# A change to a kernel

A Trainium2 kernel in Tile. Each change is traced through the code before it is run; then its result is given, and at the end why.

## The inputs

From the reference program:

~~~python
D_MODEL = 1024
BATCH = 1
SEQ = 256
DEPTH = 1
CHUNK = 64
D_A = D_MODEL
CONV_A_WIDTH = 31
D_B = D_MODEL
CONV_B_WIDTH = 3
D_C = D_MODEL
POOL_WINDOWS = (2, 4, 8, 16)
N_POOL_GROUPS = len(POOL_WINDOWS)
GROUP_C = D_C // N_POOL_GROUPS
N_BRANCHES = 3
IN_COLS = 2 * D_A + 3 * D_B + D_C + N_BRANCHES * D_MODEL
N_EXPERTS = 16
N_EXPERT_GROUPS = 4
EXPERTS_PER_GROUP = N_EXPERTS // N_EXPERT_GROUPS
TOP_K = 2
D_EXPERT = D_MODEL // 2
LN_EPS = 1e-5
DEEPNORM_ALPHA = (2 * DEPTH) ** 0.25
DEEPNORM_BETA = (8 * DEPTH) ** -0.25
kernel_name = "hybrid_conv_pool_gated_moe_trunk"
_drawn_inputs = setup_inputs
def setup_inputs(seed: int = 0) -> dict:
    key = jax.random.key(seed)
    ks = jax.random.split(key, 24)
    f32 = jnp.float32
    def nrm(k, shape, scale):
        return jax.random.normal(k, shape, f32) * scale
    L = DEPTH
    return {
        "x": nrm(ks[0], (BATCH, SEQ, D_MODEL), 1.0),
        "w_in": nrm(ks[1], (L, D_MODEL, IN_COLS), D_MODEL ** -0.5),
        "b_in": nrm(ks[2], (L, IN_COLS), 0.01),
        "conv_a_w": nrm(ks[3], (L, CONV_A_WIDTH, D_A), CONV_A_WIDTH ** -0.5),
        "conv_a_b": nrm(ks[4], (L, D_A), 0.01),
        "ln_a_g": 1.0 + nrm(ks[5], (L, D_A), 0.01),
        "ln_a_b": nrm(ks[6], (L, D_A), 0.01),
        "w_a_out": nrm(ks[7], (L, D_A, D_MODEL), D_A ** -0.5 * DEEPNORM_BETA),
        "conv_b_w": nrm(ks[8], (L, CONV_B_WIDTH, D_B), CONV_B_WIDTH ** -0.5),
        "w_b_out": nrm(ks[9], (L, D_B, D_MODEL), D_B ** -0.5 * DEEPNORM_BETA),
        "w_c_group": nrm(ks[10], (L, N_POOL_GROUPS, GROUP_C, GROUP_C), GROUP_C ** -0.5 * DEEPNORM_BETA),
        "c_scale": 1.0 + nrm(ks[11], (L, D_C), 0.01),
        "w_o": nrm(ks[12], (L, D_MODEL, D_MODEL), D_MODEL ** -0.5 * DEEPNORM_BETA),
        "b_o": nrm(ks[13], (L, D_MODEL), 0.01),
        "ln1_g": 1.0 + nrm(ks[14], (L, D_MODEL), 0.01),
        "ln1_b": nrm(ks[15], (L, D_MODEL), 0.01),
        "w_router": nrm(ks[16], (D_MODEL, N_EXPERTS), D_MODEL ** -0.5),
        "b_router": nrm(ks[17], (N_EXPERTS,), 0.01),
        "w_exp_gate": nrm(ks[18], (L, N_EXPERTS, D_MODEL, D_EXPERT), D_MODEL ** -0.5),
        "w_exp_up": nrm(ks[19], (L, N_EXPERTS, D_MODEL, D_EXPERT), D_MODEL ** -0.5),
        "w_exp_down": nrm(ks[20], (L, N_EXPERTS, D_EXPERT, D_MODEL), D_EXPERT ** -0.5 * DEEPNORM_BETA),
        "ln2_g": 1.0 + nrm(ks[21], (L, D_MODEL), 0.01),
        "ln2_b": nrm(ks[22], (L, D_MODEL), 0.01),
    }
def setup_inputs(seed=0):
    import zlib
    import numpy as np
    out = dict(_drawn_inputs(seed))
    spreads = {}
    factors = {'b_in': 4.28,
     'conv_a_b': 4.279,
     'ln_a_g': 8.0,
     'ln_a_b': 8.0,
     'c_scale': 8.0,
     'b_o': 3.445,
     'ln1_g': 3.01,
     'ln2_g': 5.504,
     'ln2_b': 5.652}
    for name, (base, spread) in spreads.items():
        noise = np.random.default_rng([zlib.crc32(name.encode()), seed]).standard_normal(out[name].shape)
        drawn = base * np.exp(spread * noise) if base else spread * noise
        out[name] = __import__('jax').numpy.asarray(drawn.astype(out[name].dtype))
    for name, factor in factors.items():
        out[name] = (out[name] * factor).astype(out[name].dtype)
    return out
~~~

## The kernel

This version passes the check below.

~~~python
from contextlib import ExitStack
import numpy as np
import concourse.bass as bass
import concourse.tile as tile
from concourse import mybir
from concourse._compat import with_exitstack
F32 = mybir.dt.float32
F32R = mybir.dt.float32r
BF = mybir.dt.bfloat16
I32 = mybir.dt.int32
AF = mybir.ActivationFunctionType
OP = mybir.AluOpType
AX = mybir.AxisListType
PSUM = bass.MemoryType.PSUM
T = 256
D = 1024
KT = 8
NE = 16
F = 512
CAP = 64
TAPS = 31
WIN = (2, 4, 8, 16)
ALPHA = 2.0 ** 0.25
EPS = 1e-5
PB, PCW, PCB, PLG, PLB, PBW, PCS, PRT = 0, 72, 320, 328, 336, 344, 368, 376
NPAR = 504
MIX = ([("A", i) for i in range(8)] + [("C", g) for g in range(4)]
       + [c for p in range(4) for c in (("X", 2 * p), ("X", 2 * p + 1), ("B", p))]
       + [("WC", 0)]
       + [c for p in range(4) for c in (("G1", p), ("G2", p), ("WB", p))]
       + [("G0", p) for p in range(4)]
       + [("WA", 0), ("WA", 1), ("WO", 0), ("WA", 2), ("WA", 3), ("WO", 1), ("WO", 2), ("WO", 3)])
EXP = []
for _e in range(NE + 1):
    if _e < NE:
        EXP += [("EG", _e, 0), ("EG", _e, 1), ("EU", _e, 0), ("EU", _e, 1)]
    if _e > 0:
        EXP += [("ED", _e - 1, 0), ("ED", _e - 1, 1)]
CHUNKS = MIX + EXP
NM = len(MIX)
def layout(i):
    w_in, wa, wb, wo = i["w_in"][0], i["w_a_out"][0], i["w_b_out"][0], i["w_o"][0]
    wc, eg, eu, ed = i["w_c_group"][0], i["w_exp_gate"][0], i["w_exp_up"][0], i["w_exp_down"][0]
    def cols(w, *starts):
        return np.stack([w[:, s:s + 128].reshape(KT, 128, 128).transpose(1, 0, 2) for s in starts], 1)
    def chunk(c):
        k, n = c[0], c[1]
        if k == "A":
            return cols(w_in, 128 * n, 1024 + 128 * n)
        if k == "C":
            return cols(w_in, 5120 + 256 * n, 5248 + 256 * n)
        if k == "X":
            return cols(w_in, 3072 + 128 * n, 4096 + 128 * n)
        if k == "B":
            return cols(w_in, 2048 + 256 * n, 2176 + 256 * n)
        if k in ("G0", "G1", "G2"):
            s = 6144 + 1024 * int(k[1]) + 256 * n
            return cols(w_in, s, s + 128)
        if k == "WA":
            return cols(wa, 256 * n, 256 * n + 128)
        if k == "WB":
            return cols(wb, 256 * n, 256 * n + 128)
        if k == "WC":
            return wc.reshape(4, 2, 128, 2, 128).transpose(2, 0, 3, 1, 4)
        if k == "WO":
            return wo[256 * n:256 * n + 256].reshape(2, 128, D).transpose(1, 0, 2)
        if k == "EG" or k == "EU":
            return (eg if k == "EG" else eu)[n][512 * c[2]:512 * c[2] + 512].reshape(4, 128, F).transpose(1, 0, 2)
        return ed[n][:, 512 * c[2]:512 * c[2] + 512].reshape(4, 128, 512).transpose(1, 0, 2)
    w = np.empty((len(CHUNKS), 128, 2048), np.float32)
    for j, c in enumerate(CHUNKS):
        w[j] = chunk(c).reshape(128, 2048)
    x = i["x"][0]
    par = np.concatenate(
        [i["b_in"][0].reshape(72, 128).T,
         i["conv_a_w"][0].reshape(TAPS, 8, 128).transpose(2, 1, 0).reshape(128, 8 * TAPS),
         i["conv_a_b"][0].reshape(8, 128).T, i["ln_a_g"][0].reshape(8, 128).T, i["ln_a_b"][0].reshape(8, 128).T,
         i["conv_b_w"][0].reshape(3, 8, 128).transpose(2, 1, 0).reshape(128, 24),
         i["c_scale"][0].reshape(8, 128).T,
         i["w_router"].reshape(8, 128, 16).transpose(1, 0, 2).reshape(128, 128)], 1)
    rows = np.concatenate([i["b_o"][0], i["ln1_g"][0], i["ln1_b"][0], i["ln2_g"][0], i["ln2_b"][0],
                           i["b_router"]])[None]
    a = {"w": w, "xt": x.T.reshape(KT, 128, T).transpose(1, 0, 2), "x": x, "par": par, "rows": rows}
    return {k: np.ascontiguousarray(np.asarray(v, np.float32)) for k, v in a.items()}
OUTS = {"out": (T, D)}
@with_exitstack
def body(ctx, tc, w, xt, x, par, rows, out, dbg=None):
    nc = tc.nc
    V, S, G, PE = nc.vector, nc.scalar, nc.gpsimd, nc.tensor
    const = ctx.enter_context(tc.tile_pool(name="const", bufs=1))
    big = ctx.enter_context(tc.tile_pool(name="big", bufs=1))
    tmp = ctx.enter_context(tc.tile_pool(name="tmp", bufs=1))
    ps = ctx.enter_context(tc.tile_pool(name="ps", bufs=1, space=PSUM))
    ctx.enter_context(tc.manual_schedule())
    nm = [0]
    def slot(tag, shape, dt=F32):
        nm[0] += 1
        return big.tile(shape, dt, name=f"{tag}_{nm[0]}", tag=tag)
    def t2k(shape, dt=F32, tag="t2k", bufs=7):
        nm[0] += 1
        return tmp.tile(shape, dt, name=f"{tag}_{nm[0]}", tag=tag, bufs=bufs)
    def bank(tag="pj", shape=(128, 2, 256)):
        nm[0] += 1
        return ps.tile(list(shape), F32, name=f"{tag}_{nm[0]}", tag=tag, bufs=4)
    raw, HI, LO, tags = {}, {}, {}, {}
    free, nxt, hold = [], [0], [0]
    def give(*names):
        free.extend(names)
        while len(free) > hold[0] and nxt[0] < len(CHUNKS):
            j = nxt[0]
            tags[j] = free.pop(0)
            raw[j] = slot(tags[j], [128, 2048])
            if j < 1:
                nc.sync.dma_start(raw[j][:, :1024], w[j, :, :1024])
                nc.sync.dma_start(raw[j][:, 1024:], w[j, :, 1024:])
            else:
                nc.sync.dma_start(raw[j], w[j])
            nxt[0] += 1
    def convert(j, cut):
        if j >= len(CHUNKS):
            return
        r = raw.pop(j)
        h = HI[j] = slot(f"H{j % 3}", [128, 2048], F32R)
        l = LO[j] = slot(f"L{j % 3}", [128, 2048], F32R)
        for a in (0, 1024):
            S.activation(h[:, a:a + 1024], r[:, a:a + 1024], AF.Copy)
        if cut:
            G.tensor_tensor(l[:, :cut], r[:, :cut], h[:, :cut].bitcast(F32), op=OP.subtract)
        if cut < 2048:
            V.tensor_tensor(l[:, cut:], r[:, cut:], h[:, cut:].bitcast(F32), op=OP.subtract)
        give(tags[j])
    XF = slot("YH", [128, KT, T])
    nc.sync.dma_start(XF[:, :4], xt[:, :4])
    P = const.tile([128, NPAR], F32, name="par")
    nc.scalar.dma_start(P, par)
    def col(base, i):
        return P[:, base + i:base + i + 1]
    give("R0")
    nc.sync.dma_start(XF[:, 4:], xt[:, 4:])
    give("R1", "R2", "R3", "R4")
    jp = const.tile([128, 128], I32, name="jp")
    G.iota(jp, pattern=[[1, 128]], base=0, channel_multiplier=-1)
    ident = const.tile([128, 128], F32, name="ident")
    V.tensor_scalar(ident, jp, 0.0, None, op0=OP.is_equal)
    ones = const.tile([128, 128], F32, name="ones")
    G.memset(ones, 1.0 / D)
    epsc = const.tile([128, 1], F32, name="epsc")
    G.memset(epsc, EPS)
    mhalf = const.tile([128, 1], F32, name="mhalf")
    G.memset(mhalf, -0.5)
    tri = const.tile([128, 128], BF, name="tri")
    V.tensor_scalar(tri, jp, 0.0, None, op0=OP.is_ge)
    oneb = const.tile([128, 128], BF, name="oneb")
    G.memset(oneb, 1.0)
    slotn = const.tile([128, CAP], F32, name="slotn")
    G.iota(slotn, pattern=[[1, CAP]], base=1, channel_multiplier=0, allow_small_or_imprecise_dtypes=True)
    g4 = const.tile([128, 8], F32, name="g4")
    G.iota(g4[:, :4], pattern=[[-1, 4]], base=4, channel_multiplier=0, allow_small_or_imprecise_dtypes=True)
    G.iota(g4[:, 4:], pattern=[[1, 4]], base=0, channel_multiplier=0, allow_small_or_imprecise_dtypes=True)
    rc = const.tile([128, 4, 16], F32, name="rc")
    G.iota(rc[:, 0], pattern=[[1, 16]], base=1, channel_multiplier=0, allow_small_or_imprecise_dtypes=True)
    V.reciprocal(rc[:, 3], rc[:, 0])
    for g in range(4):
        V.tensor_scalar(rc[:, g], rc[:, 3], float(WIN[g]), None, op0=OP.mult)
    UB = []
    for n in range(2):
        u = const.tile([128, 2 + T], F32, name=f"ub{n}")
        G.memset(u[:, :2], 0.0)
        UB.append(u)
    UP = slot("UP", [128, KT, T + TAPS - 1])
    G.memset(UP[:, :, :TAPS - 1], 0.0)
    CP = slot("M", [128, 4, 2, 15 + T])
    G.memset(CP[:, :, :, :15], 0.0)
    XH, XL = slot("XH", [128, KT, T], F32R), slot("XL", [128, KT, T], F32R)
    def halves(dh, dl, src, eng):
        S.activation(dh, src, AF.Copy)
        eng.tensor_tensor(dl, src, dh.bitcast(F32), op=OP.subtract)
    h0, l0 = HI[0], LO[0] = slot("H0", [128, 2048], F32R), slot("L0", [128, 2048], F32R)
    halves(XH[:, :4], XL[:, :4], XF[:, :4], V)
    halves(h0[:, :1024], l0[:, :1024], raw[0][:, :1024], G)
    halves(XH[:, 4:], XL[:, 4:], XF[:, 4:], V)
    halves(h0[:, 1024:], l0[:, 1024:], raw[0][:, 1024:], V)
    raw.pop(0)
    give(tags[0])
    convert(1, 1024)
    AC = slot("AC", [128, KT, T])
    later = {"V": [], "G": []}
    def put(eng, cost, f):
        later[eng].append((cost, f))
    def drain(eng, budget):
        while later[eng] and budget > 0.2:
            cost, f = later[eng].pop(0)
            budget -= cost
            f()
    def proj(j, ah, al, nk=KT, js=2, k0=0):
        p = bank()
        h, l = HI.pop(j), LO.pop(j)
        for c in range(js):
            n = 0
            for k in range(nk):
                o = (c * nk + k) * 128
                for m in (ah, al):
                    PE.matmul(p[:, c], h[:, o:o + 128], m[:, k0 + k], start=(n == 0), stop=False)
                    n += 1
            for k in range(nk):
                o = (c * nk + k) * 128
                n += 1
                PE.matmul(p[:, c], l[:, o:o + 128], ah[:, k0 + k], start=False, stop=(n == 3 * nk))
        return p
    ssum = [None]
    CA = {}
    def conv_tap(i, k):
        src = UP[:, i, k:k + T]
        wk = P[:, PCW + i * TAPS + k:PCW + i * TAPS + k + 1]
        if k == 0:
            CA[i] = bank("z", (128, T))
            V.tensor_scalar(CA[i], src, wk, col(PCB, i), op0=OP.mult, op1=OP.add)
        else:
            ca = CA[i]
            V.scalar_tensor_tensor(AC[:, i] if k == TAPS - 1 else ca, src, wk, ca, op0=OP.mult, op1=OP.add)
        if k == TAPS - 1 and i == 1:
            ssum[0] = t2k([128, T], tag="ssum", bufs=1)
            put("G", 0.6, lambda: G.tensor_tensor(ssum[0], AC[:, 0], AC[:, 1], op=OP.add))
        elif k == TAPS - 1 and i:
            put("G", 0.6, lambda: G.tensor_tensor(ssum[0], ssum[0], AC[:, i], op=OP.add))
    def ev_A(i, p):
        sg = t2k([128, T])
        S.activation(sg, p[:, 1], AF.Sigmoid, bias=col(PB, 8 + i))
        V.scalar_tensor_tensor(UP[:, i, TAPS - 1:], p[:, 0], col(PB, i), sg, op0=OP.add, op1=OP.mult)
        if i % 2:
            for k in range(TAPS):
                for n in (i - 1, i):
                    put("V", 0.4, lambda n=n, k=k: conv_tap(n, k))
    PH, PL = slot("PH", [128, KT, T], F32R), slot("PL", [128, KT, T], F32R)
    def ev_C(g, p):
        c = CP[:, g]
        for n in range(2):
            S.activation(c[:, n, 15:], p[:, n], AF.Identity, bias=col(PB, 40 + 2 * g + n))
        cur, step, wd = c, 1, WIN[g]
        st = {"c": c, "n": 1}
        def add(lev):
            nx = slot(("AL", "AH")[lev % 2], [128, 2, 15 + T])
            n, cur = st["n"], st["c"]
            lo = 2 * n - 1
            G.tensor_tensor(nx[:, :, lo:], cur[:, :, lo:], cur[:, :, lo - n:15 + T - n], op=OP.add)
            st["c"], st["n"] = nx, 2 * n
        def mean():
            cur = st["c"]
            G.tensor_tensor(cur[:, :, 15:15 + wd - 1], cur[:, :, 15:15 + wd - 1],
                            rc[:, g:g + 1, :wd - 1].to_broadcast([128, 2, wd - 1]), op=OP.mult)
            at(blk[0] + 1, lambda: minus(cur))
        def minus(cur):
            pl = t2k([128, 2, T])
            V.scalar_tensor_tensor(pl, cur[:, :, 15:], 1.0 / wd, c[:, :, 15:], op0=OP.mult, op1=OP.subtract)
            S.activation(PH[:, 2 * g:2 * g + 2], pl, AF.Copy)
            put("G", 1.2, lambda: G.tensor_tensor(PL[:, 2 * g:2 * g + 2], pl,
                                                  PH[:, 2 * g:2 * g + 2].bitcast(F32), op=OP.subtract))
        for lev in range(g + 1):
            put("G", 1.25, lambda lev=lev: add(lev))
        put("G", 10, mean)
    yconv = {}
    Y = {}
    def ev_X(i, p):
        if i == 0:
            Y["h"], Y["l"] = slot("YH", [128, KT, T], F32R), slot("YL", [128, KT, T], F32R)
        cc = t2k([128, T])
        S.activation(cc, p[:, 0], AF.Identity, bias=col(PB, 24 + i))
        u = UB[i % 2]
        V.scalar_tensor_tensor(u[:, 2:], p[:, 1], col(PB, 32 + i), cc, op0=OP.add, op1=OP.mult)
        if i % 2 == 0:
            yconv[i // 2] = t2k([128, 2, T])
        y = yconv[i // 2][:, i % 2]
        V.tensor_scalar(y, u[:, :T], col(PBW, 3 * i), None, op0=OP.mult)
        for k in (1, 2):
            V.scalar_tensor_tensor(y, u[:, k:k + T], col(PBW, 3 * i + k), y, op0=OP.mult, op1=OP.add)
    def ev_B(q, p):
        y = yconv.pop(q)
        for n in range(2):
            V.scalar_tensor_tensor(y[:, n], p[:, n], col(PB, 16 + 2 * q + n), y[:, n], op0=OP.add, op1=OP.mult)
        halves(Y["h"][:, 2 * q:2 * q + 2], Y["l"][:, 2 * q:2 * q + 2], y, G)
    MS = {}
    def wc_block(j):
        M = MS["m"] = slot("M", [128, KT, T])
        h, l = HI.pop(j), LO.pop(j)
        for g in range(4):
            p = bank()
            for c in range(2):
                n = 0
                for ws, m in ((h, PH), (h, PL), (l, PH)):
                    for k in range(2):
                        o = ((g * 2 + c) * 2 + k) * 128
                        PE.matmul(p[:, c], ws[:, o:o + 128], m[:, 2 * g + k], start=(n == 0), stop=(n == 5))
                        n += 1
            for c in range(2):
                S.activation(M[:, 2 * g + c], p[:, c], AF.Copy, scale=col(PCS, 2 * g + c))
    sig = {}
    def gate(b, q, p):
        if b == 0:
            if q == 0:
                sig["0"] = slot("PL", [128, KT, T])
            s = sig[b, q] = sig["0"][:, 2 * q:2 * q + 2]
        else:
            s = sig[b, q] = t2k([128, 2, T])
        for n in range(2):
            S.activation(s[:, n], p[:, n], AF.Sigmoid, bias=col(PB, 48 + 8 * b + 2 * q + n))
    def ev_WB(q, p):
        t = t2k([128, 2, T])
        m = MS["m"][:, 2 * q:2 * q + 2]
        G.tensor_tensor(m, m, sig[2, q], op=OP.mult)
        V.tensor_tensor(t, p, sig[1, q], op=OP.mult)
        G.tensor_tensor(m, m, t, op=OP.add)
    def ln_a(j):
        pm = bank()
        PE.matmul(pm[:, 0], ones, ssum[0], start=True, stop=True)
        sq = slot("PH", [128, KT, T])
        st = {}
        def center():
            mu = t2k([128, T])
            S.activation(mu, pm[:, 0], AF.Copy)
            for h in (slice(0, 4), slice(4, 8)):
                V.tensor_tensor(AC[:, h], AC[:, h], mu[:, None, :].to_broadcast([128, 4, T]), op=OP.subtract)
                S.activation(sq[:, h], AC[:, h], AF.Square)
        def squares():
            sv = t2k([128, T])
            V.tensor_reduce(sv, sq.rearrange("p i t -> p t i"), axis=AX.X, op=OP.add)
            st["sv"] = sv
        def var():
            pv = bank()
            PE.matmul(pv[:, 0], ones, st["sv"], start=True, stop=True)
            st["pv"] = pv
        def rstd():
            sd, var, r = t2k([128, T]), t2k([128, T]), t2k([128, T])
            V.tensor_scalar(var, st["pv"][:, 0], EPS, None, op0=OP.add)
            S.activation(sd, var, AF.Sqrt)
            V.reciprocal(r, sd)
            V.tensor_tensor(sd, r, r, op=OP.mult)
            V.scalar_tensor_tensor(sd, var, -0.5, sd, op0=OP.mult, op1=OP.mult)
            V.scalar_tensor_tensor(r, sd, 1.5, r, op0=OP.add, op1=OP.mult)
            A["h"], A["l"] = slot("AH", [128, KT, T], F32R), slot("AL", [128, KT, T], F32R)
            V.tensor_tensor(AC, AC, r[:, None, :].to_broadcast([128, KT, T]), op=OP.mult)
        def swish(i):
            s, z = t2k([128, T]), t2k([128, T])
            S.activation(s, AC[:, i], AF.Sigmoid, bias=col(PLB, i), scale=col(PLG, i))
            V.tensor_scalar(z, AC[:, i], col(PLG, i), col(PLB, i), op0=OP.mult, op1=OP.add)
            V.tensor_tensor(z, z, s, op=OP.mult)
            halves(A["h"][:, i], A["l"][:, i], z, G)
        at(j, center)
        at(j + 1, squares)
        at(j + 1, var, True)
        at(j + 2, rstd)
        for i in range(KT):
            at(j + 2 + i // 4, lambda i=i: swish(i), True)
    A = {}
    MM = {}
    def ev_WA(q, p):
        if q == 0:
            MM["h"], MM["l"] = slot("YH", [128, KT, T], F32R), slot("YL", [128, KT, T], F32R)
        t = t2k([128, 2, T])
        m = MS["m"][:, 2 * q:2 * q + 2]
        V.tensor_tensor(t, p, sig[0, q], op=OP.mult)
        V.tensor_tensor(m, m, t, op=OP.add)
        halves(MM["h"][:, 2 * q:2 * q + 2], MM["l"][:, 2 * q:2 * q + 2], m, V)
    Z = {}
    def wo_block(j, q, ts=(0, 1)):
        h, l = HI[j], LO[j]
        for t in ts:
            for half in range(2):
                if q == 0:
                    Z[t, half] = bank("z", (128, 512))
                z = Z[t, half]
                n = 0
                for ms, ws in (("h", h), ("l", h), ("h", l)):
                    for k in range(2):
                        PE.matmul(z, MM[ms][:, 2 * q + k, t * 128:t * 128 + 128],
                                  ws[:, k * 1024 + half * 512:k * 1024 + half * 512 + 512],
                                  start=(q == 0 and n == 0), stop=(q == 3 and n == 5))
                        n += 1
    done = None
    CUT = 1280
    LNA = 32
    extra, blk = {}, [0]
    def at(j, f, after=False):
        extra.setdefault((j, after), []).append(f)
    COST = {"A": .45, "C": .7, "X": 1.3, "B": .9, "WB": .7, "WA": 1.3}
    R1 = {}
    def load_res():
        R1["x"] = slot("UP", [128, 2, D])
        nc.sync.dma_start(R1["x"], x.rearrange("(t p) d -> p t d", p=128))
        R1["bo"] = slot("AC", [128, 2, D])
        nc.sync.dma_start(R1["bo"][:, 0], rows[:, :D].to_broadcast([128, D]))
        R1["ln"] = slot("PH", [128, 2, D])
        nc.sync.dma_start(R1["ln"], rows[:, D:3 * D].to_broadcast([128, 2 * D]).rearrange("p (a d) -> p a d", a=2))
        R1["br"] = const.tile([128, NE], F32, name="br")
        nc.sync.dma_start(R1["br"], rows[:, 5 * D:5 * D + NE].to_broadcast([128, NE]))
    def residual(t):
        V.scalar_tensor_tensor(R1["x"][:, t], R1["x"][:, t], ALPHA, R1["bo"][:, 0], op0=OP.mult, op1=OP.add)
    cost = 0
    for j, c in enumerate(MIX):
        kind, n = c
        blk[0] = j
        if j + 1 < NM:
            convert(j + 2, CUT)
        if done:
            done()
            done = None
        for f in extra.pop((j, False), ()):
            f()
        cost = 0
        if kind == "WC":
            wc_block(j)
        elif kind == "WO":
            if n < 2:
                wo_block(j, n)
            elif n == 3:
                for t in range(2):
                    wo_block(j - 1, 2, (t,))
                    wo_block(j, 3, (t,))
        else:
            ah, al = {"WA": lambda: (A["h"], A["l"]), "WB": lambda: (Y["h"], Y["l"])}.get(kind, lambda: (XH, XL))()
            p = proj(j, ah, al)
            f = {"A": ev_A, "C": ev_C, "X": ev_X, "B": ev_B, "WA": ev_WA, "WB": ev_WB}.get(kind)
            done = (lambda f=f, n=n, p=p: f(n, p)) if f else (lambda b=int(kind[1]), n=n, p=p: gate(b, n, p))
            cost = COST.get(kind, 0)
        for f in extra.pop((j, True), ()):
            f()
        drain("V", 5.0 - (2048 - CUT) * 1.04e-3 - cost)
        drain("G", 5.0 - CUT * 2.2e-3)
        if j == LNA:
            drain("V", 1000)
            drain("G", 1000)
            at(j + 1, lambda: ln_a(LNA + 2), True)
        if j == LNA + 6:
            load_res()
            at(j + 3, lambda: residual(0), True)
            at(j + 4, lambda: residual(1), True)
    sm = ctx.enter_context(tc.tile_pool(name="sm", bufs=1))
    def small(shape, dt=F32):
        nm[0] += 1
        return sm.tile(shape, dt, name=f"sm_{nm[0]}")
    def norm(z, g, b):
        st, mv, r = small([128, 2, 6]), small([128, 2]), small([128, 1])
        for h in range(2):
            V.bn_stats(st[:, h], z[:, 512 * h:512 * h + 512])
        V.bn_aggr(mv, st)
        V.tensor_scalar(mv[:, 1:], mv[:, 1:], EPS, None, op0=OP.add)
        G.tensor_tensor(r, mv[:, 1:], mhalf, op=OP.pow)
        V.scalar_tensor_tensor(z, z, mv[:, :1], g, op0=OP.subtract, op1=OP.mult)
        V.scalar_tensor_tensor(z, z, r, b, op0=OP.mult, op1=OP.add)
    X1 = slot("AC", [128, 2, D])
    XH, XL = slot("XH", [128, 2, D], F32R), slot("XL", [128, 2, D], F32R)
    XT = slot("UP", [128, KT, T])
    lg = small([128, 2, NE])
    for t in range(2):
        for h in range(2):
            V.tensor_tensor(X1[:, t, 512 * h:512 * h + 512], Z[t, h], R1["x"][:, t, 512 * h:512 * h + 512], op=OP.add)
        norm(X1[:, t], R1["ln"][:, 0], R1["ln"][:, 1])
    if dbg is not None:
        nc.sync.dma_start(dbg.rearrange("(t p) d -> p t d", p=128), X1)
        return
    give("AH", "AL")
    for t in range(2):
        for h in range(2):
            p = bank("pj", (128, 4, 128))
            for k in range(4):
                PE.transpose(p[:, k], X1[:, t, (4 * h + k) * 128:(4 * h + k + 1) * 128], ident)
            if h:
                V.tensor_copy(XT[:, 4:, t * 128:t * 128 + 128], p)
            else:
                S.activation(XT[:, :4, t * 128:t * 128 + 128], p, AF.Copy)
        p = bank("pj", (128, NE))
        for k in range(KT):
            PE.matmul(p, XT[:, k, t * 128:t * 128 + 128], P[:, PRT + 16 * k:PRT + 16 * k + 16],
                      start=(k == 0), stop=(k == KT - 1))
        V.tensor_tensor(lg[:, t], p, R1["br"], op=OP.add)
    halves(XH[:, 0], XL[:, 0], X1[:, 0], G)
    mx, sm_, pr = small([128, 2]), small([128, 2]), small([128, 2, 4, 4])
    prf = pr.rearrange("p t g e -> p t (g e)")
    V.tensor_reduce(mx, lg, axis=AX.X, op=OP.max)
    V.tensor_tensor(lg, lg, mx[:, :, None].to_broadcast([128, 2, NE]), op=OP.subtract)
    S.activation(lg, lg, AF.Exp)
    V.tensor_reduce(sm_, lg, axis=AX.X, op=OP.add)
    V.reciprocal(sm_, sm_)
    V.tensor_tensor(prf, lg, sm_[:, :, None].to_broadcast([128, 2, NE]), op=OP.mult)
    q8 = pr.rearrange("p t g e -> p (t g) e")
    wins, cmp = small([128, 8, 4]), small([128, 3, 8, 4])
    for s in (1, 2, 3):
        V.tensor_tensor(cmp[:, s - 1, :, :4 - s], q8[:, :, :4 - s], q8[:, :, s:], op=OP.is_ge)
    V.tensor_tensor(wins[:, :, :3], cmp[:, 0, :, :3], g4[:, None, 4:7].to_broadcast([128, 8, 3]), op=OP.add)
    V.memset(wins[:, :, 3:], 3.0)
    V.tensor_tensor(wins[:, :, 1:], wins[:, :, 1:], cmp[:, 0, :, :3], op=OP.subtract)
    for s in (2, 3):
        V.tensor_tensor(wins[:, :, :4 - s], wins[:, :, :4 - s], cmp[:, s - 1, :, :4 - s], op=OP.add)
        V.tensor_tensor(wins[:, :, s:], wins[:, :, s:], cmp[:, s - 1, :, :4 - s], op=OP.subtract)
    top, pt, gs, gm = small([128, 8, 4]), small([128, 8, 4]), small([128, 2, 4]), small([128, 2])
    V.tensor_scalar(top, wins, 1.5, None, op0=OP.is_gt)
    V.tensor_tensor(pt, q8, top, op=OP.mult)
    V.tensor_reduce(gs.rearrange("p t g -> p (t g)"), pt, axis=AX.X, op=OP.add)
    V.tensor_reduce(gm, gs, axis=AX.X, op=OP.max)
    f, fm, best = small([128, 2, 4]), small([128, 2]), small([128, 2, 4])
    V.tensor_tensor(f, gs, gm[:, :, None].to_broadcast([128, 2, 4]), op=OP.is_equal)
    V.tensor_tensor(f, f, g4[:, None, :4].to_broadcast([128, 2, 4]), op=OP.mult)
    V.tensor_reduce(fm, f, axis=AX.X, op=OP.max)
    V.tensor_tensor(best, f, fm[:, :, None].to_broadcast([128, 2, 4]), op=OP.is_equal)
    sel, selb, comb = small([128, 2, NE]), small([128, 2, NE], BF), small([128, 2, NE])
    b8 = best.rearrange("p t g -> p (t g)")[:, :, None].to_broadcast([128, 8, 4])
    def g8(a):
        return a.rearrange("p t (g e) -> p (t g) e", e=4)
    V.tensor_tensor(g8(selb), top, b8, op=OP.mult)
    V.tensor_tensor(g8(sel), top, b8, op=OP.mult)
    pp = bank("pj", (128, 3, NE))
    PE.matmul(pp[:, 0], tri, selb[:, 0], start=True, stop=True)
    PE.matmul(pp[:, 1], oneb, selb[:, 0], start=True, stop=False)
    PE.matmul(pp[:, 1], tri, selb[:, 1], start=False, stop=True)
    PE.matmul(pp[:, 2], oneb, selb[:, 0], start=True, stop=False)
    PE.matmul(pp[:, 2], oneb, selb[:, 1], start=False, stop=True)
    pos = small([128, 2, NE])
    V.tensor_tensor(pos, pp[:, :2], sel, op=OP.mult)
    PS = slot("UP", [128, 2, 2, 4, 2, CAP], F32R)
    def places(q):
        for t in range(2):
            for n in range(2):
                V.tensor_tensor(PS[:, q % 2, t, :, n],
                                pos[:, t, 4 * q:4 * q + 4, None].to_broadcast([128, 4, CAP]),
                                slotn[:, None, :].to_broadcast([128, 4, CAP]), op=OP.is_equal)
    places(0)
    halves(XH[:, 1], XL[:, 1], X1[:, 1], V)
    V.reciprocal(gm, gm)
    V.tensor_tensor(best, best, gm[:, :, None].to_broadcast([128, 2, 4]), op=OP.mult)
    V.tensor_tensor(g8(comb), pt, b8, op=OP.mult)
    rest, cnt, cnti = const.tile([128, 2, NE], F32, name="rest"), small([128, 1]), const.tile([128, 1], I32, name="cnti")
    V.scalar_tensor_tensor(rest, pos, float(CAP), comb, op0=OP.is_gt, op1=OP.mult)
    V.tensor_reduce(cnt, pp[:, 2], axis=AX.X, op=OP.max)
    V.tensor_copy(cnti, cnt)
    RI = [const.tile([128, 160], F32R, name=f"ri{t}") for t in range(2)]
    for t in range(2):
        V.tensor_copy(RI[t][:, :128], ident)
        V.tensor_copy(RI[t][:, 128:144], comb[:, t])
        V.tensor_tensor(RI[t][:, 144:], comb[:, t], RI[t][:, 128:144].bitcast(F32), op=OP.subtract)
    XG = {}
    def gather(q):
        for b in range(2):
            XG[q, b] = slot(("M", "YH")[b], [128, 4, 4, 2, CAP], F32R)
            for k in range(4):
                p = bank("pj", (128, 2, 4, CAP))
                for n, xs in enumerate((XH, XL)):
                    for t in range(2):
                        PE.matmul(p[:, n], xs[:, t, (4 * b + k) * 128:(4 * b + k + 1) * 128],
                                  PS[:, q % 2, t, :, 0], start=(t == 0), stop=(t == 1))
                o = XG[q, b][:, k]
                i = p.rearrange("p h e s -> p e h s")
                if k % 2:
                    V.tensor_copy(o, i)
                else:
                    S.activation(o, i, AF.Copy)
    PTs, CW, GU, HS, YV = {}, {}, {}, {}, {}
    acc = {}
    def slots_t(e):
        p = bank("pj", (128, 2, 160))
        for t in range(2):
            PE.matmul(p[:, t], PS[:, e // 4 % 2, t, e % 4], RI[t], start=True, stop=True)
        PTs[e] = t2k([128, 2, 128], F32R, tag="pt", bufs=3)
        S.activation(PTs[e], p[:, :, :128], AF.Copy)
        CW[e] = t2k([128, 1], tag="cw", bufs=3)
        V.tensor_reduce(CW[e], p[:, :, 128 + e:160:16], axis=AX.XY, op=OP.add)
    def gate_up(j, e, b, p):
        h, l = HI.pop(j), LO.pop(j)
        for n, ws in enumerate((h, l)):
            for k in range(4):
                PE.matmul(p, XG[e // 4, b][:, k, e % 4], ws[:, 512 * k:512 * k + 512],
                          start=(b == 0 and n == 0 and k == 0), stop=(b == 1 and n == 1 and k == 3))
    def ev_gu(e, n, p):
        t = t2k([64, 512])
        S.activation(t, p[64:], AF.Copy)
        GU[e, n] = t2k([64, 512])
        V.tensor_tensor(GU[e, n], p[:64], t, op=OP.add)
    def hidden(e):
        p = bank("pj", (128, 2, 4, 64))
        for n in range(2):
            for k in range(4):
                PE.transpose(p[:, n, k], GU[e, n][:, 128 * k:128 * k + 128], ident[:64, :64])
        s, h = t2k([128, 4, 64]), t2k([128, 4, 64])
        S.activation(s, p[:, 0], AF.Sigmoid)
        V.tensor_tensor(s, p[:, 0], s, op=OP.mult)
        V.tensor_tensor(h, p[:, 1], s, op=OP.mult)
        HS[e] = t2k([128, 4, 2, 64], F32R)
        S.activation(HS[e][:, :, 0], h, AF.Copy)
        V.tensor_tensor(HS[e][:, :, 1], h, HS[e][:, :, 0].bitcast(F32), op=OP.subtract)
    def down(j, e, b):
        h, l = HI.pop(j), LO.pop(j)
        p = bank("pj", (128, 512))
        for n, ws in enumerate((h, l)):
            for k in range(4):
                PE.matmul(p, HS[e][:, k], ws[:, 512 * k:512 * k + 512],
                          start=(n == 0 and k == 0), stop=(n == 1 and k == 3))
        return p
    def ev_down(e, b, p):
        if b == 0:
            YV[e] = slot(("YL", "PL")[e % 2], [128, 2, D], F32R)
        yh, yl = (YV[e][:, n, 512 * b:512 * b + 512] for n in range(2))
        S.activation(yh, p, AF.Copy, scale=CW[e])
        V.scalar_tensor_tensor(yl, p, CW[e], yh.bitcast(F32), op0=OP.mult, op1=OP.subtract)
    def scatter(e):
        for t in range(2):
            for b in range(2):
                if e == 0:
                    acc[t, b] = bank("z", (128, 512))
                for n in range(2):
                    PE.matmul(acc[t, b], PTs[e][:, t], YV[e][:, n, 512 * b:512 * b + 512],
                              start=(e == 0 and n == 0), stop=(e == NE - 1 and n == 1))
    CUT = 768
    convert(NM + 1, CUT)
    gather(0)
    j = NM
    pend = []
    def block(f):
        nonlocal j
        convert(j + 2, CUT)
        for g in pend:
            g()
        pend.clear()
        r = f(j)
        j += 1
        return r
    for e in range(NE + 1):
        if e < NE:
            p = bank()
            p = p.rearrange("p a b -> p (a b)")
            block(lambda j: gate_up(j, e, 0, p))
            block(lambda j: gate_up(j, e, 1, p))
            pend.append(lambda e=e, p=p: ev_gu(e, 0, p))
        if e:
            hidden(e - 1)
        if e < NE:
            p = bank()
            p = p.rearrange("p a b -> p (a b)")
            block(lambda j: gate_up(j, e, 0, p))
            block(lambda j: gate_up(j, e, 1, p))
            pend.append(lambda e=e, p=p: ev_gu(e, 1, p))
            slots_t(e)
            if e % 4 == 1 and e < NE - 4:
                places(e // 4 + 1)
            if e % 4 == 3 and e < NE - 1:
                gather(e // 4 + 1)
        if e:
            for b in range(2):
                p = block(lambda j: down(j, e - 1, b))
                pend.append(lambda e=e, b=b, p=p: ev_down(e - 1, b, p))
        if e > 1:
            scatter(e - 2)
    for g in pend:
        g()
    scatter(NE - 1)
    L2 = slot("PH", [128, 2, D])
    nc.sync.dma_start(L2, rows[:, 3 * D:5 * D].to_broadcast([128, 2 * D]).rearrange("p (a d) -> p a d", a=2))
    for t in range(2):
        for b in range(2):
            s = slice(512 * b, 512 * b + 512)
            V.scalar_tensor_tensor(X1[:, t, s], X1[:, t, s], ALPHA, acc[t, b], op0=OP.mult, op1=OP.add)
    over = nc.values_load(cnti[0:1, 0:1], min_val=0, max_val=T)
    with tc.If(over > CAP):
        xs, xt_ = slot("R1", [128, 2, D]), slot("R2", [128, KT, T])
        V.tensor_tensor(xs, XH.bitcast(F32), XL.bitcast(F32), op=OP.add)
        for t in range(2):
            for h in range(2):
                p = bank("pj", (128, 4, 128))
                for k in range(4):
                    PE.transpose(p[:, k], xs[:, t, (4 * h + k) * 128:(4 * h + k + 1) * 128], ident)
                V.tensor_copy(xt_[:, 4 * h:4 * h + 4, t * 128:t * 128 + 128], p)
        for e in range(NE):
            wt = {}
            for n, (kind, b) in enumerate((k, b) for k in ("EG", "EU", "ED") for b in range(2)):
                wt[kind, b] = slot(("H0", "H1", "H2", "L0", "L1", "L2")[n], [128, 4, 512])
                nc.sync.dma_start(wt[kind, b], w[CHUNKS.index((kind, e, b))].rearrange("p (k f) -> p k f", k=4))
            for t in range(2):
                gu = []
                for kind in ("EG", "EU"):
                    p = bank("pj", (128, 512))
                    for k in range(KT):
                        PE.matmul(p, xt_[:, k, t * 128:t * 128 + 128], wt[kind, k // 4][:, k % 4],
                                  start=(k == 0), stop=(k == KT - 1))
                    gu.append(p)
                h, hT = t2k([128, 512]), t2k([128, 4, 128])
                S.activation(h, gu[0], AF.Sigmoid)
                V.tensor_tensor(h, gu[0], h, op=OP.mult)
                V.tensor_tensor(h, gu[1], h, op=OP.mult)
                V.tensor_scalar(h, h, rest[:, t, e:e + 1], None, op0=OP.mult)
                p = bank("pj", (128, 4, 128))
                for k in range(4):
                    PE.transpose(p[:, k], h[:, 128 * k:128 * k + 128], ident)
                V.tensor_copy(hT, p)
                for b in range(2):
                    p = bank("pj", (128, 512))
                    for k in range(4):
                        PE.matmul(p, hT[:, k], wt["ED", b][:, k], start=(k == 0), stop=(k == 3))
                    V.tensor_tensor(X1[:, t, 512 * b:512 * b + 512], X1[:, t, 512 * b:512 * b + 512], p, op=OP.add)
    for t in range(2):
        norm(X1[:, t], L2[:, 0], L2[:, 1])
        nc.sync.dma_start(out[t * 128:t * 128 + 128], X1[:, t])
def build(nc, arrays, stage=9):
    aps = {n: nc.dram_tensor(n, a.shape, mybir.dt.from_np(a.dtype), kind="ExternalInput").ap()
           for n, a in arrays.items()}
    outs = {n: nc.dram_tensor(n, s, F32, kind="ExternalOutput").ap() for n, s in OUTS.items()}
    with tile.TileContext(nc) as tc:
        body(tc, **aps, **outs, dbg=outs["out"] if stage < 9 else None)
def kernel(**inputs):
    import concourse.bacc as _bacc
    from concourse.bass_utils import run_bass_kernel_spmd as _run
    arrays = layout({k: np.asarray(v) for k, v in inputs.items()})
    nc = _bacc.Bacc("TRN2", target_bir_lowering=False, num_devices=1)
    build(nc, arrays)
    r = _run(nc, [arrays], core_ids=[0])
    return r.results[0]["out"].reshape(1, T, D)
~~~

## The check

Each version is built for the chip and then run in the instruction-level simulator with its race detector on. The run must end, and the outputs must be finite and agree with the reference within bounds. A version can fail by a data race, a semaphore race, a deadlock, NaN or inf, wrong values, a read of memory that it has not written, or a refusal by the build. The simulator fills memory that was never written with NaN and refuses most reads of bytes that still belong to an earlier tile. Tile gives a tile its slot at its first write; tiles of one tag take their slots in the order in which the code first writes them, while other ready work may be reordered; a deadlock over slots is found when the kernel is built. The race detector takes semaphore waits and drains, with what follows from them, as order. Queue order serves between TensorE's matmuls and transposes, except in the row-tile case below; on another engine it does not order a compute instruction's write after an earlier compute instruction's read, whatever the distance. It also counts as data races, when nothing orders them, two engines on one PSUM bank and 32-partition quadrant, reads included; two matmuls from different row tiles of one tiling mode into one bank and quadrant; and two Pool instructions in which different Q7 cores both read or both write the same 16 partitions, the cores being counted from each operand's start partition. A wait on an engine's compute instruction covers its earlier compute instructions. Most reads of SBUF or PSUM bytes last written under another tensor's name are refused, padding included.

## Change 1, to the kernel above

~~~diff
--- before.py
+++ after.py
@@ -22,8 +22,8 @@
 WIN = (2, 4, 8, 16)
 ALPHA = 2.0 ** 0.25
 EPS = 1e-5
-PB, PCW, PCB, PLG, PLB, PBW, PCS, PRT = 0, 72, 320, 328, 336, 344, 368, 376
-NPAR = 504
+PB, PCW, PCB, PLG, PLB, PBW, PCS, PRT, P1G, P1B = 0, 72, 320, 328, 336, 344, 368, 376, 504, 512
+NPAR = 520
 MIX = ([("A", i) for i in range(8)] + [("C", g) for g in range(4)]
        + [c for p in range(4) for c in (("X", 2 * p), ("X", 2 * p + 1), ("B", p))]
        + [("WC", 0)]
@@ -77,7 +77,8 @@
          i["conv_a_b"][0].reshape(8, 128).T, i["ln_a_g"][0].reshape(8, 128).T, i["ln_a_b"][0].reshape(8, 128).T,
          i["conv_b_w"][0].reshape(3, 8, 128).transpose(2, 1, 0).reshape(128, 24),
          i["c_scale"][0].reshape(8, 128).T,
-         i["w_router"].reshape(8, 128, 16).transpose(1, 0, 2).reshape(128, 128)], 1)
+         i["w_router"].reshape(8, 128, 16).transpose(1, 0, 2).reshape(128, 128),
+         i["ln1_g"][0].reshape(8, 128).T, i["ln1_b"][0].reshape(8, 128).T], 1)
     rows = np.concatenate([i["b_o"][0], i["ln1_g"][0], i["ln1_b"][0], i["ln2_g"][0], i["ln2_b"][0],
                            i["b_router"]])[None]
     a = {"w": w, "xt": x.T.reshape(KT, 128, T).transpose(1, 0, 2), "x": x, "par": par, "rows": rows}
@@ -117,7 +118,7 @@
                 nc.sync.dma_start(raw[j], w[j])
             nxt[0] += 1
     def convert(j, cut):
-        if j >= len(CHUNKS):
+        if j >= len(CHUNKS) or j not in raw:
             return
         r = raw.pop(j)
         h = HI[j] = slot(f"H{j % 3}", [128, 2048], F32R)
@@ -394,11 +395,23 @@
         nc.sync.dma_start(R1["br"], rows[:, 5 * D:5 * D + NE].to_broadcast([128, NE]))
     def residual(t):
         V.scalar_tensor_tensor(R1["x"][:, t], R1["x"][:, t], ALPHA, R1["bo"][:, 0], op0=OP.mult, op1=OP.add)
+    RT = {}
+    def router_consts():
+        gw = RT["w"] = const.tile([128, KT, NE], F32, name="gw")
+        wr = P[:, PRT:PRT + 128].rearrange("p (k e) -> p k e", e=NE)
+        V.tensor_tensor(gw, wr, P[:, P1G:P1G + KT, None].to_broadcast([128, KT, NE]), op=OP.mult)
+        bw, bs = t2k([128, KT, NE]), t2k([128, NE])
+        V.tensor_tensor(bw, wr, P[:, P1B:P1B + KT, None].to_broadcast([128, KT, NE]), op=OP.mult)
+        V.tensor_reduce(bs, bw.rearrange("p k e -> p e k"), axis=AX.X, op=OP.add)
+        pb = bank("pj", (128, NE))
+        PE.matmul(pb, ones, bs, start=True, stop=True)
+        RT["b"] = const.tile([128, NE], F32, name="rb")
+        V.scalar_tensor_tensor(RT["b"], pb, float(D), R1["br"], op0=OP.mult, op1=OP.add)
     cost = 0
     for j, c in enumerate(MIX):
         kind, n = c
         blk[0] = j
-        if j + 1 < NM:
+        if j + 2 < NM:
             convert(j + 2, CUT)
         if done:
             done()
@@ -409,12 +422,8 @@
         if kind == "WC":
             wc_block(j)
         elif kind == "WO":
-            if n < 2:
+            if n == 0:
                 wo_block(j, n)
-            elif n == 3:
-                for t in range(2):
-                    wo_block(j - 1, 2, (t,))
-                    wo_block(j, 3, (t,))
         else:
             ah, al = {"WA": lambda: (A["h"], A["l"]), "WB": lambda: (Y["h"], Y["l"])}.get(kind, lambda: (XH, XL))()
             p = proj(j, ah, al)
@@ -431,64 +440,100 @@
             at(j + 1, lambda: ln_a(LNA + 2), True)
         if j == LNA + 6:
             load_res()
+            at(j + 2, router_consts, True)
             at(j + 3, lambda: residual(0), True)
-            at(j + 4, lambda: residual(1), True)
+            at(j + 4, lambda: (residual(1), give("AC")), True)
+        if c == ("G0", 3):
+            give("XH", "XL")
+        if c == ("WA", 3):
+            give("AH", "AL")
+        if c == ("WO", 1):
+            give("PL")
     sm = ctx.enter_context(tc.tile_pool(name="sm", bufs=1))
     def small(shape, dt=F32):
         nm[0] += 1
         return sm.tile(shape, dt, name=f"sm_{nm[0]}")
-    def norm(z, g, b):
-        st, mv, r = small([128, 2, 6]), small([128, 2]), small([128, 1])
-        for h in range(2):
+    wins = small([128, 8, 4])
+    V.tensor_copy(wins, g4[:, None, 4:].to_broadcast([128, 8, 4]))
+    def stats(z, halves=(0, 1), st=None):
+        st = st or small([128, 2, 6])
+        for h in halves:
             V.bn_stats(st[:, h], z[:, 512 * h:512 * h + 512])
+        return st
+    def scale_of(st):
+        mv, r = small([128, 2]), small([128, 1])
         V.bn_aggr(mv, st)
         V.tensor_scalar(mv[:, 1:], mv[:, 1:], EPS, None, op0=OP.add)
         G.tensor_tensor(r, mv[:, 1:], mhalf, op=OP.pow)
-        V.scalar_tensor_tensor(z, z, mv[:, :1], g, op0=OP.subtract, op1=OP.mult)
-        V.scalar_tensor_tensor(z, z, r, b, op0=OP.mult, op1=OP.add)
-    X1 = slot("AC", [128, 2, D])
-    XH, XL = slot("XH", [128, 2, D], F32R), slot("XL", [128, 2, D], F32R)
-    XT = slot("UP", [128, KT, T])
+        return mv[:, :1], r
+    X1 = R1["x"]
     lg = small([128, 2, NE])
-    for t in range(2):
+    XT = {}
+    def norm1(t):
+        z = X1[:, t]
         for h in range(2):
-            V.tensor_tensor(X1[:, t, 512 * h:512 * h + 512], Z[t, h], R1["x"][:, t, 512 * h:512 * h + 512], op=OP.add)
-        norm(X1[:, t], R1["ln"][:, 0], R1["ln"][:, 1])
-    if dbg is not None:
-        nc.sync.dma_start(dbg.rearrange("(t p) d -> p t d", p=128), X1)
-        return
-    give("AH", "AL")
-    for t in range(2):
+            V.tensor_tensor(z[:, 512 * h:512 * h + 512], Z[t, h], z[:, 512 * h:512 * h + 512], op=OP.add)
+        mu, r = scale_of(stats(z))
+        for h in range(2):
+            V.tensor_scalar(z[:, 512 * h:512 * h + 512], z[:, 512 * h:512 * h + 512], mu, r,
+                            op0=OP.subtract, op1=OP.mult)
+    def turn(t):
+        if t == 0:
+            XT["t"] = slot("M", [128, KT, T])
         for h in range(2):
             p = bank("pj", (128, 4, 128))
             for k in range(4):
                 PE.transpose(p[:, k], X1[:, t, (4 * h + k) * 128:(4 * h + k + 1) * 128], ident)
-            if h:
-                V.tensor_copy(XT[:, 4:, t * 128:t * 128 + 128], p)
+            o = XT["t"][:, 4 * h:4 * h + 4, t * 128:t * 128 + 128]
+            if h and t:
+                V.tensor_copy(o, p)
             else:
-                S.activation(XT[:, :4, t * 128:t * 128 + 128], p, AF.Copy)
+                S.activation(o, p, AF.Copy)
+    def affine1(t):
+        z = X1[:, t]
+        V.tensor_tensor(z, z, R1["ln"][:, 0], op=OP.mult)
+        V.tensor_tensor(z, z, R1["ln"][:, 1], op=OP.add)
+    def logits(t):
         p = bank("pj", (128, NE))
         for k in range(KT):
-            PE.matmul(p, XT[:, k, t * 128:t * 128 + 128], P[:, PRT + 16 * k:PRT + 16 * k + 16],
-                      start=(k == 0), stop=(k == KT - 1))
-        V.tensor_tensor(lg[:, t], p, R1["br"], op=OP.add)
+            PE.matmul(p, XT["t"][:, k, t * 128:t * 128 + 128], RT["w"][:, k], start=(k == 0), stop=(k == KT - 1))
+        V.tensor_tensor(lg[:, t], p, RT["b"], op=OP.add)
+    for q in (1, 2, 3):
+        wo_block(NM - 4 + q, q, (0,))
+    dummy = small([128, 1])
+    S.activation(dummy, epsc, AF.Exp)
+    norm1(0)
+    hold[0] = 2
+    wo_block(NM - 3, 1, (1,))
+    convert(NM, 2048)
+    wo_block(NM - 2, 2, (1,))
+    turn(0)
+    affine1(0)
+    wo_block(NM - 1, 3, (1,))
+    XH, XL = slot("YH", [128, 2, D], F32R), slot("YL", [128, 2, D], F32R)
+    norm1(1)
+    logits(0)
+    turn(1)
+    affine1(1)
     halves(XH[:, 0], XL[:, 0], X1[:, 0], G)
+    halves(XH[:, 1], XL[:, 1], X1[:, 1], V)
+    logits(1)
+    give("PH", "UP")
     mx, sm_, pr = small([128, 2]), small([128, 2]), small([128, 2, 4, 4])
     prf = pr.rearrange("p t g e -> p t (g e)")
     V.tensor_reduce(mx, lg, axis=AX.X, op=OP.max)
     V.tensor_tensor(lg, lg, mx[:, :, None].to_broadcast([128, 2, NE]), op=OP.subtract)
     S.activation(lg, lg, AF.Exp)
+    S.activation(dummy, epsc, AF.Sigmoid)
+    convert(NM + 1, 2048)
     V.tensor_reduce(sm_, lg, axis=AX.X, op=OP.add)
     V.reciprocal(sm_, sm_)
     V.tensor_tensor(prf, lg, sm_[:, :, None].to_broadcast([128, 2, NE]), op=OP.mult)
     q8 = pr.rearrange("p t g e -> p (t g) e")
-    wins, cmp = small([128, 8, 4]), small([128, 3, 8, 4])
+    cmp = small([128, 3, 8, 4])
     for s in (1, 2, 3):
         V.tensor_tensor(cmp[:, s - 1, :, :4 - s], q8[:, :, :4 - s], q8[:, :, s:], op=OP.is_ge)
-    V.tensor_tensor(wins[:, :, :3], cmp[:, 0, :, :3], g4[:, None, 4:7].to_broadcast([128, 8, 3]), op=OP.add)
-    V.memset(wins[:, :, 3:], 3.0)
-    V.tensor_tensor(wins[:, :, 1:], wins[:, :, 1:], cmp[:, 0, :, :3], op=OP.subtract)
-    for s in (2, 3):
+    for s in (1, 2, 3):
         V.tensor_tensor(wins[:, :, :4 - s], wins[:, :, :4 - s], cmp[:, s - 1, :, :4 - s], op=OP.add)
         V.tensor_tensor(wins[:, :, s:], wins[:, :, s:], cmp[:, s - 1, :, :4 - s], op=OP.subtract)
     top, pt, gs, gm = small([128, 8, 4]), small([128, 8, 4]), small([128, 2, 4]), small([128, 2])
@@ -501,29 +546,27 @@
     V.tensor_tensor(f, f, g4[:, None, :4].to_broadcast([128, 2, 4]), op=OP.mult)
     V.tensor_reduce(fm, f, axis=AX.X, op=OP.max)
     V.tensor_tensor(best, f, fm[:, :, None].to_broadcast([128, 2, 4]), op=OP.is_equal)
-    sel, selb, comb = small([128, 2, NE]), small([128, 2, NE], BF), small([128, 2, NE])
+    sel, comb = small([128, 2, NE], BF), small([128, 2, NE])
     b8 = best.rearrange("p t g -> p (t g)")[:, :, None].to_broadcast([128, 8, 4])
     def g8(a):
         return a.rearrange("p t (g e) -> p (t g) e", e=4)
-    V.tensor_tensor(g8(selb), top, b8, op=OP.mult)
     V.tensor_tensor(g8(sel), top, b8, op=OP.mult)
     pp = bank("pj", (128, 3, NE))
-    PE.matmul(pp[:, 0], tri, selb[:, 0], start=True, stop=True)
-    PE.matmul(pp[:, 1], oneb, selb[:, 0], start=True, stop=False)
-    PE.matmul(pp[:, 1], tri, selb[:, 1], start=False, stop=True)
-    PE.matmul(pp[:, 2], oneb, selb[:, 0], start=True, stop=False)
-    PE.matmul(pp[:, 2], oneb, selb[:, 1], start=False, stop=True)
+    PE.matmul(pp[:, 0], tri, sel[:, 0], start=True, stop=True)
+    PE.matmul(pp[:, 1], oneb, sel[:, 0], start=True, stop=False)
+    PE.matmul(pp[:, 1], tri, sel[:, 1], start=False, stop=True)
+    PE.matmul(pp[:, 2], oneb, sel[:, 0], start=True, stop=False)
+    PE.matmul(pp[:, 2], oneb, sel[:, 1], start=False, stop=True)
     pos = small([128, 2, NE])
     V.tensor_tensor(pos, pp[:, :2], sel, op=OP.mult)
-    PS = slot("UP", [128, 2, 2, 4, 2, CAP], F32R)
+    PS = slot("M", [128, 2, 2, 4, 2, CAP], F32R)
     def places(q):
-        for t in range(2):
-            for n in range(2):
+        for n in range(2):
+            for t in range(2):
                 V.tensor_tensor(PS[:, q % 2, t, :, n],
                                 pos[:, t, 4 * q:4 * q + 4, None].to_broadcast([128, 4, CAP]),
                                 slotn[:, None, :].to_broadcast([128, 4, CAP]), op=OP.is_equal)
     places(0)
-    halves(XH[:, 1], XL[:, 1], X1[:, 1], V)
     V.reciprocal(gm, gm)
     V.tensor_tensor(best, best, gm[:, :, None].to_broadcast([128, 2, 4]), op=OP.mult)
     V.tensor_tensor(g8(comb), pt, b8, op=OP.mult)
@@ -537,9 +580,11 @@
         V.tensor_copy(RI[t][:, 128:144], comb[:, t])
         V.tensor_tensor(RI[t][:, 144:], comb[:, t], RI[t][:, 128:144].bitcast(F32), op=OP.subtract)
     XG = {}
+    xg_slots = [free.pop(0), free.pop(0)]
+    hold[0] = 0
     def gather(q):
         for b in range(2):
-            XG[q, b] = slot(("M", "YH")[b], [128, 4, 4, 2, CAP], F32R)
+            XG[q, b] = slot(xg_slots[b], [128, 4, 4, 2, CAP], F32R)
             for k in range(4):
                 p = bank("pj", (128, 2, 4, CAP))
                 for n, xs in enumerate((XH, XL)):
@@ -595,7 +640,7 @@
         return p
     def ev_down(e, b, p):
         if b == 0:
-            YV[e] = slot(("YL", "PL")[e % 2], [128, 2, D], F32R)
+            YV[e] = slot(yv_slots[e % 2], [128, 2, D], F32R)
         yh, yl = (YV[e][:, n, 512 * b:512 * b + 512] for n in range(2))
         S.activation(yh, p, AF.Copy, scale=CW[e])
         V.scalar_tensor_tensor(yl, p, CW[e], yh.bitcast(F32), op0=OP.mult, op1=OP.subtract)
@@ -608,8 +653,9 @@
                     PE.matmul(acc[t, b], PTs[e][:, t], YV[e][:, n, 512 * b:512 * b + 512],
                               start=(e == 0 and n == 0), stop=(e == NE - 1 and n == 1))
     CUT = 768
-    convert(NM + 1, CUT)
     gather(0)
+    convert(NM + 2, CUT)
+    hold[0] = 2
     j = NM
     pend = []
     def block(f):
@@ -641,24 +687,40 @@
                 places(e // 4 + 1)
             if e % 4 == 3 and e < NE - 1:
                 gather(e // 4 + 1)
+        if e == 1:
+            yv_slots = [free.pop(0), free.pop(0)]
+            hold[0] = 0
         if e:
             for b in range(2):
                 p = block(lambda j: down(j, e - 1, b))
                 pend.append(lambda e=e, b=b, p=p: ev_down(e - 1, b, p))
         if e > 1:
             scatter(e - 2)
+        if e == NE - 1:
+            L2 = slot(free.pop(0), [128, 2, D])
+            nc.sync.dma_start(L2, rows[:, 3 * D:5 * D].to_broadcast([128, 2 * D]).rearrange("p (a d) -> p a d", a=2))
+            X1 = slot(free.pop(0), [128, 2, D])
+            for t in range(2):
+                V.tensor_tensor(X1[:, t], XH[:, t].bitcast(F32), XL[:, t].bitcast(F32), op=OP.add)
     for g in pend:
         g()
     scatter(NE - 1)
-    L2 = slot("PH", [128, 2, D])
-    nc.sync.dma_start(L2, rows[:, 3 * D:5 * D].to_broadcast([128, 2 * D]).rearrange("p (a d) -> p a d", a=2))
-    for t in range(2):
-        for b in range(2):
+    def norm2(o):
+        sc = [scale_of(st[t]) for t in range(2)]
+        for t in range(2):
+            V.scalar_tensor_tensor(o[:, t], X1[:, t], sc[t][0], L2[:, 0], op0=OP.subtract, op1=OP.mult)
+            V.scalar_tensor_tensor(o[:, t], o[:, t], sc[t][1], L2[:, 1], op0=OP.mult, op1=OP.add)
+            nc.sync.dma_start(out[t * 128:t * 128 + 128], o[:, t])
+    st = {}
+    for b in range(2):
+        for t in range(2):
             s = slice(512 * b, 512 * b + 512)
             V.scalar_tensor_tensor(X1[:, t, s], X1[:, t, s], ALPHA, acc[t, b], op0=OP.mult, op1=OP.add)
+            st[t] = stats(X1[:, t], (b,), st.get(t))
+    norm2(slot(free.pop(0), [128, 2, D]))
     over = nc.values_load(cnti[0:1, 0:1], min_val=0, max_val=T)
     with tc.If(over > CAP):
-        xs, xt_ = slot("R1", [128, 2, D]), slot("R2", [128, KT, T])
+        xs, xt_ = slot(free.pop(0), [128, 2, D]), slot(free.pop(0), [128, KT, T])
         V.tensor_tensor(xs, XH.bitcast(F32), XL.bitcast(F32), op=OP.add)
         for t in range(2):
             for h in range(2):
@@ -693,9 +755,9 @@
                     for k in range(4):
                         PE.matmul(p, hT[:, k], wt["ED", b][:, k], start=(k == 0), stop=(k == 3))
                     V.tensor_tensor(X1[:, t, 512 * b:512 * b + 512], X1[:, t, 512 * b:512 * b + 512], p, op=OP.add)
-    for t in range(2):
-        norm(X1[:, t], L2[:, 0], L2[:, 1])
-        nc.sync.dma_start(out[t * 128:t * 128 + 128], X1[:, t])
+        for t in range(2):
+            st[t] = stats(X1[:, t])
+        norm2(slot(free.pop(0), [128, 2, D]))
 def build(nc, arrays, stage=9):
     aps = {n: nc.dram_tensor(n, a.shape, mybir.dt.from_np(a.dtype), kind="ExternalInput").ap()
            for n, a in arrays.items()}
~~~

### Trace

1. The hunks in order.
   - `par` grows to 520 columns by `P1G`, `P1B`.
   - `convert` returns silently if `j not in raw`.
   - New `router_consts` (tiles `gw`, `rb`, one "pj" bank).
   - MIX converts only while `j + 2 < NM`. WO1 to WO3 leave the loop.
   - Tags "AC", "XH", "XL", "AH", "AL", "PL" are given early as raw slots.
   - `wins` is preset. `norm` is split into `stats`, `scale_of`, `norm1`, `affine1`, and the old loop's transposes and router matmuls become `turn` and `logits`.
   - X1 goes to "UP" (`R1["x"]`), XT and PS go to "M", XH/XL to "YH"/"YL".
   - `sel` becomes BF and `selb` goes.
   - XG, YV, L2, the late X1, xs, xt_ and the output tile take tags from `free`, governed by `hold`.
   - X1 is rebuilt from XH + XL. `norm2` runs before the If and again inside it.

2. Parameters. `ln1_g.reshape(8,128).T` puts channel 128k+p at partition p, column k. `w_router` has the same [p, k, e] order. 376+128=504, so `P1G`=504, `P1B`=512 and the width of 520 agree. `P` is loaded whole at the start. The logits become norm·(g·W) plus b·W plus `b_router`. `ones` holds 1/1024 and the result is scaled by `float(D)`, so `rb` is exact in form.

3. Is `R1["br"]` written before `router_consts` reads it? NM = 8+4+12+1+12+4+8 = 49, with G0 at 37-40, WA0 41, WA1 42, WO0 43, WA2 44, WA3 45, WO1 46, WO2 47, WO3 48. `load_res` runs at j=38 and DMAs `br`; `router_consts` runs at j=40. The write is earlier in the trace, under that tile. `pb` takes the next of four "pj" banks; only block 40's projection is still pending, so no slot cycle forms.

4. Early gives.
   - "XH"/"XL" come after the projection of block 40, the last reader.
   - "AC" comes after `residual(1)` at block 42, the last reader of `bo`.
   - "AH"/"AL" come after the projection of block 45.
   - "PL" comes after block 46, whose `done()` ran `ev_WA(3)`, the last reader of `sig["0"]`.
   
   Each next tile is traced after the old tile's last access, so Tile's release wait points backward.

5. Raw accounting in MIX. Five slots start; `convert(j)` issues chunk j+5. Block 40 issues 47, then the gives issue 48 and 49. Block 41 gives 50, block 42 gives 51 and 52, 43 gives 53, 44 gives 54, 45 gives 55, 56, 57, and 46 gives 58 and 59. Live raw is 49..59, eleven tiles on R0-R4 plus six tags. The counts agree.

6. Does the hold starve or mix tags? With `hold[0] = 2`, `convert(49)` leaves free=[t49]. `give("PH","UP")` makes three entries and t49 receives chunk 60. `convert(50)` adds t50 and PH receives chunk 61. `xg_slots` = [UP, t50], both present. "UP" held X1, whose last reads are the halves and transposes already traced; PH held `ln`, last read by `affine1(1)`. `hold` returns to 0 and `convert(51)` issues 62. Live raw is 52..62, eleven of thirteen slots.

7. The expert loop. Block 49 calls `convert(51)`, which is already popped: the new guard returns. Converts 52 and 53 fill the hold, 54 issues 63, and 58 issues 67 leaving [t57, t58]. At e=1, before the down blocks, those become `yv_slots`. The first `ev_down` is called from `pend` inside block 58, after that assignment. Thereafter `convert(j)` issues j+9: `convert(59)` issues 68. With 145 chunks, `convert(135)` issues 144. The guard therefore never skips a chunk still needed.

8. H/L rotation. Chunk 49 uses H1, last held by 46; `wo_block(46,1,(1,))` precedes `convert(NM)`. Chunk 50 uses H2, held by 47, read before `turn(0)`. Chunk 51 uses H0, held by 48, read by `wo_block(NM - 1, 3, (1,))` much earlier. `cut`=2048 gives the whole subtraction to GpSimd from SBUF, which is legal.

9. The `Z` sums. `wo_block(43,0)` starts all four "z" banks. Token tile 0 receives q=1,2,3 and then tile 1 receives q=1,2,3, with `stop` at q=3. Each matmul group has a bank to itself, so no `first_mm` clears another group, the hazard the Trainium skill's PSUM page describes. `norm1(0)` reads banks that the later tile-1 matmuls do not touch.

10. X1 order. `norm1` leaves the unscaled normal in "UP"; `turn` transposes it, then `affine1` scales in place. The write after TensorE's reads is a tracked access. XT in "M" follows the last `MS["m"]` read at block 46. XH/XL take "YH"/"YL" after `wo_block(48,3,(1,))`, the last reader of `MM`. PS takes "M" after `logits(1)`.

11. `wins` starts as 0,1,2,3. The s=1 trip adds cmp to 0..2 and subtracts it from 1..3, exactly the removed lines. `sel` in bf16 holds only 0 or 1, and VectorE computes in fp32 internally, so `pos` is unchanged.

12. The end. Converts 136..144 leave nine tags by e=15: L2 and X1 take two, `o` one, leaving six; the If takes three more. X1 = XH + XL is written before its ALPHA read. XH/XL are never overwritten since YV and XG moved. Is the stats tile complete? b=0 writes `st[:, 0]` and b=1 writes `st[:, 1]` of the same tile through `st.get(t)`, before `bn_aggr`. `norm2` writes `o` and leaves X1 intact, so the If may correct X1 and store again; new stats are made there. Both stores use traced access to `out`, and the mean load of 32 per expert is far below CAP=64.

13. Space, in bytes, with 32-byte padding. The big tags are 20×8192+8192... the count needs care: R 5, H/L 6, XH/XL, YH/YL, PH/PL, AH/AL 8, AC 1, making 20×8192=163840, plus UP 9152 and M 8672: 181664. tmp is 14336+1024+3072+96=18528. const was about 8320 and grows by 64+512+64 to 8960. sm was about 2240 and grows by two norms' tiles (256) and `dummy` (32) and shrinks by 128: 2400.

14. Step 13's broken product is superseded by its 20-slot sum. The total is 211552, below about 208 KiB (224 KiB less 16 KiB) by 1440. It fits.

15. Numerics. XH + XL keeps a rounded high part and a rounded remainder, close to fp32. The router stays fp32, so selection flips are improbable. The dummy Exp and Sigmoid read the written `epsc` and write only `dummy`.

16. No fault was found. The riskiest new access is XG and the raw DMAs reusing "UP" and "PH"; it is closed by `give("PH", "UP")` standing after `affine1(1)` and both halves. Remaining doubt lies in the 1440-byte margin and `st or small(...)` on a tile. The forecast is a pass.

Verdict before the run: it passes the check (chance of passing: 82 in 100).

### Result

The version passed the check.

## Why change 1 passed

A near version deadlocked:

~~~text
DeadlockException: Deadlock detected!
Tile R1_937_6141 (needed by I-6143, InstTensorTensor from kernel.py::724) is waiting for a slot of tag 'R1' of pool 'big' (bufs=1); all of that tag's slots are held by R1_922_6038.
Tile H0_963_6264 (needed by I-6265, InstDMACopy from kernel.py::735) is waiting for a slot of tag 'H0' of pool 'big' (bufs=1); all of that tag's slots are held by H0_943_6168.
If the tiles on a line above must be live at the same time, raise bufs= for their tag or give some of them another tag.
  line 772, in kernel: build(nc, arrays)
  line 765, in build: with tile.TileContext(nc) as tc:
~~~

From that version to this one:

~~~diff
--- before.py
+++ after.py
@@ -718,8 +718,8 @@
             V.scalar_tensor_tensor(X1[:, t, s], X1[:, t, s], ALPHA, acc[t, b], op0=OP.mult, op1=OP.add)
             st[t] = stats(X1[:, t], (b,), st.get(t))
-    norm2(slot("R2", [128, 2, D]))
+    norm2(slot(free.pop(0), [128, 2, D]))
     over = nc.values_load(cnti[0:1, 0:1], min_val=0, max_val=T)
     with tc.If(over > CAP):
-        xs, xt_ = slot("R1", [128, 2, D]), slot("R2", [128, KT, T])
+        xs, xt_ = slot(free.pop(0), [128, 2, D]), slot(free.pop(0), [128, KT, T])
         V.tensor_tensor(xs, XH.bitcast(F32), XL.bitcast(F32), op=OP.add)
         for t in range(2):
@@ -758,5 +758,5 @@
         for t in range(2):
             st[t] = stats(X1[:, t])
-        norm2(slot("R1", [128, 2, D]))
+        norm2(slot(free.pop(0), [128, 2, D]))
 def build(nc, arrays, stage=9):
     aps = {n: nc.dram_tensor(n, a.shape, mybir.dt.from_np(a.dtype), kind="ExternalInput").ap()
~~~

The easiest break is the overflow branch. Tags move through `free`, so a tag's holder depends on the whole chunk rotation. By recount, chunks 136 to 144 hold R0, R1, R2, AH, PL, XL, PH, R4, AC, and `free` has that order at the end of e=15. `L2 = slot(free.pop(0), ...)` takes R0 and the late `X1` takes R1. The output tile takes R2.

`X1` lives on through the `tc.If`, which adds to it and normalises it. `xs, xt_ = slot(free.pop(0), ...), slot(free.pop(0), ...)` takes AH and PL, and the second output tile takes XL. None belongs to a live tile.

The near version wrote `slot("R1", [128, 2, D])` for `xs`. The message has R1_937, needed by a tensor_tensor, waiting for R1_922. By the tag walk the latter is `X1`, whose last reads come after `xs`. Tag R1 has bufs=1, as the message says, so the wait has no end. H0_963 is e=1's weight tile behind e=0's H0_943: counting names from 937 gives both, likely a consequence of the stalled `xs`. The last `norm2(slot("R1", ...))` would ask for `X1`'s slot again (not run alone). The rule comes from the message and the code's `bufs=1`.

On a chip. No chip run of this version is shown, and a pass in the simulator leaves that open.

The trace in hindsight. The forecast was right. Step 12 decided it: nine tags left, two for `L2` and `X1`, one for `o`, six for a branch that takes three. It counted pops without naming tags, so it never showed that R1 belongs to `X1`, and step 16 ranked "UP" and "PH" first instead.

Steps 13 and 14 are false in one figure. Step 13: "const was about 8320 and grows by 64+512+64 to 8960"; the padded tiles sum to 8288, growing to 8928. Step 14: "The total is 211552 ... by 1440"; it is 211520, leaving about 1,300 of about 212,800. Step 16 repeats the false 1440-byte margin.

The run settles the doubts on space and on `st or small(...)`. The mean load of 32 in step 12 does not show whether the branch ran.

To carry over. When tags of a bufs=1 pool are handed out from a rotating list, check each remaining hard-coded tag against the tag that every still-live tile has drawn, including inside a conditional that may rarely run.
